# A change to a kernel

A Trainium2 kernel in Tile. Each change is traced through the code before it is run; then its result is given, and at the end why.

## The inputs

From the reference program:

~~~python
D_MODEL = 1024
BATCH = 1
SEQ = 512
DEPTH = 2
EPS = 1e-6
GLA_HEADS = 4
GLA_DK = 128
GLA_DV = 256
GLA_GATE_RANK = 16
GLA_GATE_TAU = 16.0
GLA_CHUNK = 64
GLA_PROJ = GLA_HEADS * (2 * GLA_DK + 2 * GLA_DV) + GLA_GATE_RANK
SWA_HEADS = 16
SWA_KV_HEADS = 4
SWA_GROUP = SWA_HEADS // SWA_KV_HEADS
SWA_HEAD_DIM = 64
SWA_WINDOW = 128
SWA_BLOCK = 128
ROT_DIM = SWA_HEAD_DIM // 4
ROPE_THETA = 500000.0
PEER_HEADS = 8
PEER_N_KEYS = 128
PEER_EXPERTS = PEER_N_KEYS * PEER_N_KEYS
PEER_TOPK = 16
PEER_QDIM = 256
PEER_BLOCK = 128
kernel_name = "yoco_gla_swa_sink_peer_block"
_drawn_inputs = setup_inputs
def setup_inputs(seed: int = 0) -> dict:
    key = jax.random.key(seed)
    ks = jax.random.split(key, 24)
    n_a = DEPTH // 2
    n_b = DEPTH - n_a
    D = D_MODEL
    f32 = jnp.float32
    def nrm(k, shape, scale):
        return jax.random.normal(k, shape, f32) * scale
    positions = (jax.random.randint(ks[2], (BATCH, 1), 0, 4096, dtype=jnp.int32)
                 + jnp.arange(SEQ, dtype=jnp.int32)[None, :])
    return {
        "x": nrm(ks[0], (BATCH, SEQ, D), 1.0),
        "c": nrm(ks[1], (BATCH, D), 1.0),
        "positions": positions,
        "mod_w": nrm(ks[3], (DEPTH, D, 6 * D), 0.5 * D ** -0.5),
        "mod_b": nrm(ks[4], (DEPTH, 6 * D), 0.02),
        "norm_g": 1.0 + nrm(ks[5], (DEPTH, 2, D), 0.02),
        "gla_w_in": nrm(ks[6], (n_a, D, GLA_PROJ), D ** -0.5),
        "gla_w_g2": nrm(ks[7], (n_a, GLA_GATE_RANK, GLA_HEADS * GLA_DK), GLA_GATE_RANK ** -0.5),
        "gla_b_g2": nrm(ks[8], (n_a, GLA_HEADS * GLA_DK), 0.1),
        "gla_norm_g": 1.0 + nrm(ks[9], (n_a, GLA_DV), 0.02),
        "gla_w_out": nrm(ks[10], (n_a, GLA_HEADS * GLA_DV, D), (GLA_HEADS * GLA_DV) ** -0.5),
        "kv_mod_w": nrm(ks[11], (D, 2 * D), 0.5 * D ** -0.5),
        "kv_mod_b": nrm(ks[12], (2 * D,), 0.02),
        "kv_norm_g": 1.0 + nrm(ks[13], (D,), 0.02),
        "kv_w": nrm(ks[14], (D, 2 * SWA_KV_HEADS * SWA_HEAD_DIM), D ** -0.5),
        "swa_w_q": nrm(ks[15], (n_b, D, SWA_HEADS * SWA_HEAD_DIM), D ** -0.5),
        "swa_sinks": nrm(ks[16], (n_b, SWA_HEADS), 0.5),
        "swa_w_out": nrm(ks[17], (n_b, SWA_HEADS * SWA_HEAD_DIM, D), (SWA_HEADS * SWA_HEAD_DIM) ** -0.5),
        "peer_w_q": nrm(ks[18], (DEPTH, D, PEER_HEADS * PEER_QDIM), D ** -0.5),
        "peer_subkeys": nrm(ks[19], (DEPTH, 2, PEER_N_KEYS, PEER_QDIM // 2), (PEER_QDIM // 2) ** -0.5),
        "peer_u": nrm(ks[20], (DEPTH, PEER_EXPERTS, D), D ** -0.5),
        "peer_v": nrm(ks[21], (DEPTH, PEER_EXPERTS, D), PEER_HEADS ** -0.5),
        "final_norm_g": 1.0 + nrm(ks[22], (D,), 0.02),
    }
def setup_inputs(seed=0):
    import zlib
    import numpy as np
    out = dict(_drawn_inputs(seed))
    spreads = {}
    factors = {'norm_g': 3.698,
     'gla_b_g2': 4.578,
     'gla_norm_g': 7.888,
     'kv_mod_b': 8.0,
     'kv_norm_g': 8.0,
     'swa_sinks': 64.0,
     'final_norm_g': 8.078}
    for name, (base, spread) in spreads.items():
        noise = np.random.default_rng([zlib.crc32(name.encode()), seed]).standard_normal(out[name].shape)
        drawn = base * np.exp(spread * noise) if base else spread * noise
        out[name] = __import__('jax').numpy.asarray(drawn.astype(out[name].dtype))
    for name, factor in factors.items():
        out[name] = (out[name] * factor).astype(out[name].dtype)
    return out
~~~

## The kernel

This version passes the check below. Parts that the changes do not touch are left out, as marked.

~~~python
import math
from contextlib import ExitStack, contextmanager
import concourse.bass as bass
import concourse.tile as tile
from concourse import mybir
from concourse.bass import ds, ts
from concourse.masks import make_identity
from concourse._compat import with_exitstack
F32 = mybir.dt.float32
F32R = mybir.dt.float32r
F16 = mybir.dt.float16
I32 = mybir.dt.int32
# ... lines 13 to 15 left out
AX = mybir.AxisListType
PSUM = bass.MemoryType.PSUM
P = 128
D = 1024
KT = 8
S = 512
NB = 4
EPS = 1e-6
HG = 4
DV = 256
CH = 64
NH = 8
NK = 128
TOPK = 16
# ... lines 30 to 34 left out
NBD = 3
TG = 16
OB = 2
NA = 16
GSC = 2.0 ** 14
PACE = [[1.0] * 16 + [2.25] * 16 + [2.9] * 64 + [3.5] * 32, [1.0] * 16 + [2.0] * 16 + [2.3] * 64 + [2.7] * 32]
@with_exitstack
def kernel_body(ctx, tc, x, c_col, pos, mod_w, mod_b, norm_g, w_in, w_gl, w_g2, b_g2, gla_ng, gla_wo,
                      kv_mod_w, kv_mod_b, kv_ng, kv_w, swa_wq, sinks, swa_wo, peer_wq, subk, peer_u, peer_v,
                      u_t, v_t, fin_g, out):
    nc = tc.nc
    const = ctx.enter_context(tc.tile_pool(name="const", bufs=1))
    mid = ctx.enter_context(tc.tile_pool(name="mid", bufs=1))
# ... lines 48 to 54 stand in the diff
            def __enter__(self):
                self.save = tc.cur_priority
                tc.cur_priority = marks.get(base, base)
            def __exit__(self, *a):
                marks[base] = tc.cur_priority
                tc.cur_priority = self.save
        return _Prio()
    def cload(ap, shape, name, dt=F32):
        t = const.tile(shape, dt, tag=name, name=name)
        nc.sync.dma_start(t, ap)
        return t
    ident = const.tile([P, P], F32, tag="ident", name="ident")
    make_identity(nc, ident)
# ... lines 68 to 71 left out
    starts = const.tile([P, 16, TOPK], F16, tag="starts", name="starts")
    for j in range(16):
        nc.gpsimd.memset(starts[:, j, :], float(STARTS[j]))
    iob = const.tile([P, NK, TG], F16, tag="iob", name="iob")
    nc.gpsimd.iota(iob, [[1, NK], [0, TG]], base=0, channel_multiplier=0, allow_small_or_imprecise_dtypes=True)
    c_sb = cload(c_col, [P, KT], "c_sb")
    cs = const.tile([P, KT], F32, tag="cs", name="cs")
    nc.scalar.activation(cs, c_sb, AF.Silu)
    ng_sb = cload(norm_g, [P, 2, 2, KT], "ng_sb")
    modb_sb = cload(mod_b, [P, 2, 48], "modb_sb")
    kvmb_sb = cload(kv_mod_b, [P, 16], "kvmb_sb")
    kvng_sb = cload(kv_ng, [P, KT], "kvng_sb")
    grow = [dram.tile([1, D], F32, name=f"grow{l}", tag=f"grow{l}") for l in range(2)]
# ... lines 85 to 90 stand in the diff
        r = []
        for kt in range(0, KT, n):
            t = pool.tile([P, n, 512], F32, tag=tag, name="w", bufs=bufs)
            nc.sync.dma_start(t, ap[kt // 4, :, kt % 4:kt % 4 + n, :])
            r.append(t)
        return lambda kt: r[kt // n][:, kt % n, :]
    def gemv(env, w_ap, ch0, nchunk, b_sb, r):
        for ch in range(ch0, ch0 + nchunk):
            acc = env.tmp.tile([P, 512], F32, tag=env.t2k, name="gacc", bufs=2)
            w = stream_w(env, w_ap[ch])
            nc.vector.tensor_scalar_mul(acc, w(0), cs[:, 0:1])
            for kt in range(1, KT):
                nc.vector.scalar_tensor_tensor(acc, w(kt), cs[:, kt:kt + 1], acc, op0=ALU.mult, op1=ALU.add)
            with tc.high_priority():
                col = ps_tile(env, "tr")
                for q in range(4):
                    nc.tensor.matmul(col[:, q:q + 1], acc[:, ts(q, P)], ones1, start=True, stop=True)
                nc.vector.tensor_tensor(r[:, ts(ch, 4)], col[:, 0:4], b_sb[:, ts(ch, 4)], op=ALU.add)
    def mod_scale(sc, g, name):
        a = const.tile([P, KT], F32, tag=name, name=name)
        nc.vector.scalar_tensor_tensor(a, sc, 1.0, g, op0=ALU.add, op1=ALU.mult)
        return a
    def rstd_of(env, src, n, scr):
        ss = env.small.tile([P, 1], F32, tag="ss", name="ss")
        nc.scalar.activation(scr, src, AF.Square, accum_out=ss)
        sd = env.small.tile([P, 1], F32, tag="sd", name="sd")
        nc.scalar.activation(sd, ss, AF.Sqrt, bias=epsb, scale=1.0 / n)
# ... lines 118 to 124 stand in the diff
        for half in range(2):
# ... lines 126 to 135 stand in the diff
            for q in range(4):
                nc.tensor.transpose(pt[:, ts(q, P)], src[:, ts(half * 4 + q, P)], ident)
            nc.scalar.copy(dst[:, ts(half, 4), :], pt.rearrange("p (k t) -> p k t", t=P))
    def bcast_half(env, col, half, dst):
        pt = ps_tile(env, "tr")
        for q in range(4):
            kt = half * 4 + q
            nc.tensor.matmul(pt[:, ts(q, P)], col[:, kt:kt + 1].to_broadcast([P, P]), ident, start=True, stop=True)
        nc.scalar.copy(dst, pt)
    def gated_add(env, X, half, y, gate):
        t = env.tmp.tile([P, 512], F32, tag=env.t2k, name="ga")
        nc.vector.tensor_tensor(t, y, gate, op=ALU.mult)
        nc.vector.tensor_tensor(X[:, ts(half, 512)], X[:, ts(half, 512)], t, op=ALU.add)
    def rope_tables():
# ... lines 150 to 163 left out
        for lsb in (2.0 ** -4, 2.0 ** -11, 2.0 ** -18):
            v = math.floor(rest / lsb) * lsb
            pieces.append(v)
            rest -= v
        pieces.append(rest)
        k = const.tile([P, NB, 8], F32, tag="kk", name="kk")
        nc.vector.tensor_scalar(k, ang, 1.0 / two_pi, magic, op0=ALU.mult, op1=ALU.add)
        nc.vector.tensor_scalar_add(k, k, -magic)
        for v in pieces:
            nc.vector.scalar_tensor_tensor(ang, k, -v, ang, op0=ALU.mult, op1=ALU.add)
# ... lines 174 to 185 left out
    def rope(env, t, nh, b):
        v = t.rearrange("p (h d) -> p h d", d=64)
        x1, x2 = v[:, :, 0:8], v[:, :, 8:16]
        cb = co[:, b, :].unsqueeze(1).to_broadcast([P, nh, 8])
        sb = sn[:, b, :].unsqueeze(1).to_broadcast([P, nh, 8])
        r = [env.small.tile([P, nh, 8], F32, tag=f"rope{i}", name=f"rope{i}", bufs=1) for i in range(4)]
        for o, a, m in ((r[0], x1, cb), (r[1], x2, sb), (r[2], x2, cb), (r[3], x1, sb)):
            nc.vector.tensor_tensor(o, a, m, op=ALU.mult)
        nc.vector.tensor_tensor(x1, r[0], r[1], op=ALU.subtract)
        nc.vector.tensor_tensor(x2, r[2], r[3], op=ALU.add)
# ... lines 196 to 199 left out
        pool, n, bufs = env.w3
        for kt in range(0, KT, n):
# ... lines 202 to 215 left out
    def gla(mod, mod_first, mod_more, finish):
        left = ExitStack()
        gq = left.enter_context(tc.tile_pool(name="gq", bufs=1, reuse_waits="tile"))
        def mm_tile():
            return ps_tile(env, "mm")
        qt = gq.tile([P, HG, S], F32, name="qt")
# ... lines 222 to 234 left out
        with tc.tile_pool(name="gla", bufs=1, reuse_waits="tile") as gp1, \
                tc.tile_pool(name="glaps", bufs=1, space=PSUM, reuse_waits="tile") as gps:
# ... lines 237 to 243 left out
            for b in range(NB):
                xt = gp1.tile([P, D], F32, tag="xt", name="xt", bufs=2)
                nc.sync.dma_start(xt, x[ts(b, P), :])
                xn = gp1.tile([P, D], F32, tag="xn", name="xn")
                r = rstd_of(env, xt, D, xn)
                nc.vector.tensor_scalar_mul(xn, xt, r)
                for half in range(2):
                    pt = ps_tile(env, "tr")
# ... lines 252 to 254 left out
            A, B = mod_first()
# ... lines 256 to 293 left out
            for h in range(HG):
                pl = ps_tile(env, "tr")
                nc.tensor.matmul(pl, wg2[:, ts(h, P)], glT, start=True, stop=True)
                nc.scalar.activation(Z[:, h, :], pl, AF.Identity, bias=bg2[:, h:h + 1])
            nc.scalar.activation(AZ, Z, AF.Abs)
            nc.scalar.activation(AZ, AZ, AF.Exp, scale=-1.0)
            nc.scalar.activation(AZ, AZ, AF.Ln, bias=1.0)
            for h in range(HG):
                z, az = Z[:, h, :], AZ[:, h, :]
                nc.vector.scalar_tensor_tensor(z, z, 0.0, az, op0=ALU.min, op1=ALU.subtract)
                nc.vector.tensor_scalar_mul(z, z, 1.0 / 16.0)
                bT = gp1.tile([P, S], F32, name="bT")
                nc.vector.tensor_tensor_scan(bT, seg, z, 0.0, op0=ALU.mult, op1=ALU.add)
                b3 = bT.rearrange("p (c t) -> p c t", t=CH)
                nc.scalar.activation(az, bT, AF.Exp)
                nc.vector.tensor_tensor(qt[:, h, :], qt[:, h, :], az, op=ALU.mult)
                nc.vector.tensor_copy(dec[:, h, :], az.rearrange("p (c t) -> p c t", t=CH)[:, :, CH - 1])
                dl = gp1.tile([P, S], F32, name="dl")
                nc.vector.tensor_tensor(dl.rearrange("p (c t) -> p c t", t=CH),
                                        b3[:, :, CH - 1:CH].to_broadcast([P, S // CH, CH]), b3, op=ALU.subtract)
                nc.scalar.activation(dl, dl, AF.Exp)
                nc.vector.tensor_tensor(dl, kt_[:, h, :], dl, op=ALU.mult)
                nc.scalar.activation(bT, bT, AF.Exp, scale=-1.0)
                nc.vector.tensor_tensor(kt_[:, h, :], kt_[:, h, :], bT, op=ALU.mult)
                pt = ps_tile(env, "tr")
                for b in range(NB):
                    nc.tensor.transpose(pt[:, ts(b, P)], dl[:, ts(b, P)], ident)
                nc.scalar.copy(kd[:, :, h, :], pt.rearrange("p (b t) -> p b t", b=NB))
            for ch in range(2, 6):
                pvs = [mm_tile() for _ in range(NB)]
                for kt, wh, wl in split_w(env, w_in[ch]):
                    for b in range(NB):
                        mm3k(pvs[b], kt, hHg[:, kt, ts(b, P)], hLg[:, kt, ts(b, P)], wh, wl)
                for b, pv in enumerate(pvs):
                    if ch < 4:
                        nc.scalar.copy(V[:, b, ts(ch - 2, 512)], pv)
                    else:
                        nc.scalar.activation(SG[:, b, ts(ch - 4, 512)], pv, AF.Silu)
            mod_more()
        with tc.tile_pool(name="gla2", bufs=1, reuse_waits="tile") as g2, \
                tc.tile_pool(name="glaps2", bufs=1, space=PSUM, reuse_waits="tile") as gps:
            env = Env()
            env.psum = {"tr": (gps, "tr", 1), "mm": (gps, "mm", 2)}
            env.rpsum = {"mm": (gps, "rA", 1), "sc": (gps, "rA", 1), "tr": (gps, "rT", 1)}
            env.tmp, env.t2k, env.small, env.big, env.xn = g2, "t2k", g2, g2, "O"
            env.w = (g2, "wo", 2, 3)
            gate = g2.tile([P, D], F32, tag="gate", name="gate")
            for half in range(2):
                bcast_half(env, mod[:, 16:24], half, gate[:, ts(half, 512)])
            for b in range(NB):
                O = g2.tile([P, D], F32, name="O")
                for h in range(HG):
                    po = gps.tile([P, DV], F32, tag="po", name="po")
                    psc = mm_tile()
                    nc.tensor.matmul(psc[:, :P], kt_[:, h, ts(b, P)], qt[:, h, ts(b, P)], start=True, stop=True)
                    sc = scT[h % 2]
                    nc.vector.copy_predicated(sc, mask, psc[:, :P])
                    for i in range(2):
                        lo = b * P + i * CH
                        hs = slice(i * CH, (i + 1) * CH)
                        nc.tensor.matmul(po[hs, :], sc[hs, hs], V[hs, b, ts(h, DV)], start=True, stop=False)
                        nc.tensor.matmul(po[hs, :], qt[:, h, lo:lo + CH], st[:, h, :], start=False, stop=True)
                        pss = mm_tile()
                        nc.tensor.matmul(pss[:, :DV], kd[hs, b, h, :], V[hs, b, ts(h, DV)], start=True, stop=True)
                        nc.vector.scalar_tensor_tensor(st[:, h, :], st[:, h, :], dec[:, h, 2 * b + i:2 * b + i + 1],
                                                       pss[:, :DV], op0=ALU.mult, op1=ALU.add)
                    scr = g2.tile([P, DV], F32, name="scr")
                    r = rstd_of(env, po, DV, scr)
                    nc.vector.scalar_tensor_tensor(O[:, ts(h, DV)], po, r, SG[:, b, ts(h, DV)], op0=ALU.mult,
                                                   op1=ALU.mult)
                oT = g2.tile([P, KT, P], F32, name="oT")
                for half in range(2):
                    pt = ps_tile(env, "tr")
                    for q in range(4):
                        nc.tensor.transpose(pt[:, ts(q, P)], O[:, ts(half * 4 + q, P)], ident)
                    for q in range(4):
                        nc.scalar.mul(oT[:, half * 4 + q, :], pt[:, ts(q, P)], ng[:, q % 2:q % 2 + 1])
                xt = g2.tile([P, D], F32, tag="xt", name="xt2")
                nc.sync.dma_start(xt, x[ts(b, P), :])
                for ch in range(2):
                    w = stream_w(env, gla_wo[ch])
                    py = mm_tile()
                    for kt in range(KT):
                        nc.tensor.matmul(py, oT[:, kt, :], w(kt), start=kt == 0, stop=kt == KT - 1)
                    gated_add(env, xt, ch, py, gate[:, ts(ch, 512)])
                finish(env, g2, b, xt)
        left.close()
    def topk16(pool, sets, n):
        rest = [pool.tile([P, n], F32, tag=f"s2_{n}", name="s2", bufs=len(sets)) for _ in sets]
# ... lines 383 to 392 left out
    def lookup(pool, key, codes, table, name):
        eq = pool.tile([P, 16, NH, TOPK], F16, tag="eq", name="eq")
        k4 = key.rearrange("p (h k) -> p h k", k=TOPK).unsqueeze(1).to_broadcast([P, 16, NH, TOPK])
        nc.vector.tensor_tensor(eq, codes.unsqueeze(2).to_broadcast([P, 16, NH, TOPK]), k4, op=ALU.is_equal)
        nc.vector.tensor_tensor(eq, eq, table, op=ALU.mult)
        n = 8
        while n > 1:
            nc.vector.tensor_tensor(eq[:, 0:n], eq[:, 0:n], eq[:, n:2 * n], op=ALU.add)
            n //= 2
        o = pool.tile([P, NH * TOPK], F32, tag=name, name=name)
        e = eq.rearrange("p j h k -> p j (h k)")
        nc.vector.tensor_tensor(o, e[:, 0, :], e[:, 1, :], op=ALU.add)
        return o
    def route(pool, v16, i16):
# ... lines 407 to 417 stand in the diff
            n = ROWS[a]
            nc.vector.tensor_tensor(cand[:, :, o:o + n], v4[:, :, 1, 0:n],
                                    v4[:, :, 0, a:a + 1].to_broadcast([P, NH, n]), op=ALU.add)
            o += n
        nc.vector.tensor_tensor(cand[:, :, o:o + 8], v4[:, :, 0, 8:16],
                                v4[:, :, 1, 0:1].to_broadcast([P, NH, 8]), op=ALU.add)
        cv = pool.tile([P, NH, TOPK], F32, tag="cv", name="cv")
        ci = pool.tile([P, NH, TOPK], U32, tag="ci", name="ci")
        for h4 in range(0, NH, 4):
            topk16(pool, [(cand[:, h, :], cv[:, h, :], ci[:, h, :]) for h in range(h4, h4 + 4)], NCAND)
        cif = pool.tile([P, NH * TOPK], F16, tag="cif", name="cif")
        nc.vector.tensor_copy(cif, ci.rearrange("p h k -> p (h k)"))
        row = pool.tile([P, NH * TOPK], F16, tag="row", name="row")
        nc.vector.tensor_scalar(row, cif, float(STARTS[1]), float(STARTS[1]), op0=ALU.is_ge, op1=ALU.mult)
        for s0, s1 in zip(STARTS[1:7], STARTS[2:8]):
            t = pool.tile([P, NH * TOPK], F16, tag="rowt", name="rowt", bufs=2)
            nc.vector.tensor_scalar(t, cif, float(s1), float(s1 - s0), op0=ALU.is_ge, op1=ALU.mult)
            nc.vector.tensor_tensor(row, row, t, op=ALU.add)
        t = pool.tile([P, NH * TOPK], F16, tag="rowt", name="rowt", bufs=2)
# ... lines 437 to 444 stand in the diff
        sm = pool.tile([P, NH], F32, tag="sm", name="sm")
        nc.vector.tensor_reduce(sm, g, AX.X, ALU.add)
        rs = pool.tile([P, NH], F32, tag="rsm", name="rsm")
        nc.vector.reciprocal(rs, sm)
        nc.vector.tensor_tensor(g, g, rs.unsqueeze(2).to_broadcast([P, NH, TOPK]), op=ALU.mult)
        return g, i1, i2
    def route_front(env, l, hT, rp):
        v16 = rp.tile([P, 16, TOPK], F32, tag="v16", name="v16")
        i16 = rp.tile([P, 16, TOPK], U32, tag="i16", name="i16")
        wpool, wtag, _, wbufs = env.w
        for ch in range(4):
            pq = ps_tile(env, "mm")
            for q in range(4):
                w = wpool.tile([P, KT, P], F32, tag=wtag, name="w", bufs=wbufs)
                nc.sync.dma_start(w, peer_wq[l, ch * 4 + q])
                for kt in range(KT):
                    nc.tensor.matmul(pq[:, ts(q, P)], w[:, kt, :], hT[:, kt, :], start=kt == 0, stop=kt == KT - 1)
            qq = env.big.tile([P, 512], F32, tag=env.qq, name="qq")
            nc.scalar.copy(qq, pq)
            psc = ps_tile(env, "sc")
            for q in range(4):
                nc.tensor.matmul(psc[:, ts(q, P)], qq[:, ts(q, P)], sk_sb[l][:, q % 2, :], start=True, stop=True)
            sc = env.tmp.tile([P, 512], F32, tag=env.t2k, name="scg", bufs=env.scb)
            nc.scalar.copy(sc, psc)
            topk16(rp, [(sc[:, ts(q, P)], v16[:, ch * 4 + q, :], i16[:, ch * 4 + q, :]) for q in range(4)], NK)
        return route(rp, v16, i16)
    def route_block(env, l, b, hT, rp):
        g, i1, i2 = route_front(env, l, hT, rp)
        sl = ts(b - 1, P)
        pt = ps_tile(env, "tr")
        for q, t in enumerate((i1, i2, g.rearrange("p h k -> p (h k)"))):
            nc.tensor.transpose(pt[:, ts(q, P)], t, ident)
        nc.scalar.copy(i1T[:, sl], pt[:, 0:P])
        nc.scalar.copy(i2T[:, sl], pt[:, P:2 * P])
        gT = rp.tile([P, P], F32, tag="gT", name="gT")
        nc.scalar.mul(gT, pt[:, 2 * P:3 * P], GSC)
        nc.vector.tensor_copy(ghl[:, 0, sl], gT)
        nc.vector.tensor_tensor(ghl[:, 1, sl], gT, ghl[:, 0, sl], op=ALU.subtract)
    def dense(l, yps, obase):
        Y = []
        first = []
        with tc.tile_pool(name="dna", bufs=1, reuse_waits="tile") as da, \
                tc.tile_pool(name="dnb", bufs=1, reuse_waits="tile") as dp, \
                tc.tile_pool(name="dns", bufs=1, reuse_waits="tile") as ds_:
# ... lines 489 to 492 left out
            def group(qt, t16):
                if qt == 0:
                    pm = yps.tile([P, 16, 32], F32, tag=f"y{t16 % 3}{t16 // 3 % 2}", name="pm0")
                else:
                    pm = psa.tile([P, 16, 32], F32, tag="pm", name="pmb")
# ... lines 498 to 519 left out
            def act(i, out):
# ... lines 521 to 524 left out
                pa = psa.tile([P, 512], F32, tag="pa", name="pa")
# ... lines 526 to 543 left out
            def stage2(i, VH, VL, WH, WL):
                for b in range(NBD):
# ... lines 546 to 554 left out
            Y += [[yps.tile([P, 512], F32, tag=f"y{b}{h}", name="Y") for h in range(2)] for b in range(NBD)]
# ... lines 556 to 568 left out
                cur = nxt
        return Y, first
    def dense_end(fp, Y, gcol, X):
        gate = fp.tile([P, D], F32, tag="gate", name="gate")
        env = Env()
        env.psum = {"tr": (psa, "pa", 1)}
        env.tmp, env.t2k = fp, "t2k"
        for h in range(2):
            bcast_half(env, gcol, h, gate[:, ts(h, 512)])
        for b in range(NBD):
            nc.sync.dma_start(X[b], xs[b + 1])
# ... lines 580 to 586 stand in the diff
            gt = env.tmp.tile([P, 512], F32, tag=env.t2k, name="gt")
            bcast_half(env, gcol, h, gt)
            nc.sync.dma_start(grow[l][:, ts(h, 512)], gt[0:1, :])
        return ht
    def gather_sel(env, l, hT, rp):
        g, i1, i2 = route_front(env, l, hT, rp)
        nc.vector.scalar_tensor_tensor(i2, i1, float(NK), i2, op0=ALU.mult, op1=ALU.add)
        if l:
            nc.vector.tensor_scalar_add(i2, i2, float(l * NE))
        ei = mid.tile([P, NH * TOPK], I32, tag="ei", name="ei")
        nc.vector.tensor_copy(ei, i2)
        gk = mid.tile([P, NH * TOPK], F32, tag="gk", name="gk")
        nc.vector.tensor_copy(gk, g.rearrange("p h k -> p (h k)"))
        return ei, gk
    def gather_back(l, at, ht, ei, gk):
        steps = []
        for c, n in enumerate(PACE[l]):
            done = int(sum(PACE[l][:c]) + n)
            steps += [c] * (done - len(steps))
        steps += [NK - 1] * (2 * NH * TOPK - len(steps))
        def row(name):
            return gb.tile([P, D], F32, tag="gw", name=name, bufs=4)
        def fetch(table, i):
            u = row("gu")
            nc.gpsimd.indirect_dma_start(out=u, out_offset=None, in_=table,
# ... lines 612 to 614 left out
        for i in range(NH * TOPK):
            u = fetch(peer_u, i)
            with tc.issue_after(at[steps[i]].ins):
                nc.vector.scalar_tensor_tensor(u, u, 1.0, ht, op0=ALU.mult, op1=ALU.mult, accum_out=a[:, i:i + 1])
        nc.scalar.activation(a, a, AF.Gelu)
        nc.vector.tensor_tensor(a, a, gk, op=ALU.mult)
        y = mid.tile([P, D], F32, tag="gY", name="yg")
        for i in range(NH * TOPK):
            u = fetch(peer_v, i)
            with tc.issue_after(at[steps[NH * TOPK + i]].ins):
                if i == 0:
                    nc.vector.tensor_scalar_mul(y, u, a[:, 0:1])
                else:
                    nc.vector.scalar_tensor_tensor(y, u, a[:, i:i + 1], y, op0=ALU.mult, op1=ALU.add)
        gt = row("gt")
        nc.sync.dma_start(gt, grow[l].partition_broadcast(P))
        X = row("gx")
        nc.sync.dma_start(X, xs[0])
        nc.vector.tensor_tensor(y, y, gt, op=ALU.mult)
        nc.vector.tensor_tensor(y, y, X, op=ALU.add)
        if l == 0:
            nc.sync.dma_start(xs[0], y)
        else:
            fg, o = row("gfg"), row("gfo")
            nc.sync.dma_start(fg, fin_g.partition_broadcast(P))
            genv.small = gb
            r = rstd_of(genv, y, D, o)
            nc.vector.scalar_tensor_tensor(o, y, r, fg, op0=ALU.mult, op1=ALU.mult)
            nc.sync.dma_start(out[ts(0, P), :], o)
    def final(env, X, b):
        fg = env.big.tile([P, D], F32, tag=env.fg, name="fg", bufs=env.fgb)
        nc.sync.dma_start(fg, fin_g.partition_broadcast(P))
        o = env.big.tile([P, D], F32, tag=env.xn, name="fo")
        r = rstd_of(env, X, D, o)
        nc.vector.scalar_tensor_tensor(o, X, r, fg, op0=ALU.mult, op1=ALU.mult)
        nc.sync.dma_start(out[ts(b, P), :], o)
    def kv_finish(env, b, pk, KT_out, V_out):
        kk = env.tmp.tile([P, 512], F32, tag=env.t2k, name="kk")
        nc.scalar.copy(kk[:, :256], pk[:, :256])
        nc.scalar.copy(V_out, pk[:, 256:])
        rope(env, kk[:, :256], 4, b)
        pt = ps_tile(env, "tr")
# ... lines 657 to 737 stand in the diff
            w = stream_w(env, swa_wo[ch])
            py = ps_tile(env, "mm")
            for kt in range(KT):
                nc.tensor.matmul(py, oT[:, kt, :], w(kt), start=kt == 0, stop=kt == KT - 1)
            gated_add(env, X0, ch, py, gt)
# ... lines 743 to 775 stand in the diff
                for kt in range(KT):
# ... lines 777 to 803 stand in the diff
                peer_h(env, b, XD[b - 1], A4, B4, hT)
                with prio(rbase):
                    route_block(renv, 1, b, hT, sr)
    co, sn = rope_tables()
    snk = const.tile([P, 16], F32, tag="snk", name="snk")
    nc.sync.dma_start(snk, sinks.partition_broadcast(P))
    msk = const.tile([P, 2 * P], F32, tag="msk", name="msk")
    nc.gpsimd.memset(msk, 0.0)
    nc.gpsimd.affine_select(out=msk[:, 0:P], in_=msk[:, 0:P], compare_op=ALU.is_gt, fill=-1.0e30, base=0,
                            pattern=[[1, P]], channel_multiplier=-1)
    nc.gpsimd.affine_select(out=msk[:, P:], in_=msk[:, P:], compare_op=ALU.is_ge, fill=-1.0e30, base=0,
# ... lines 815 to 818 left out
    i1T = mid.tile([P, TD], F16, tag="i1T", name="i1T")
    i2T = mid.tile([P, TD], F16, tag="i2T", name="i2T")
    ghl = mid.tile([P, 2, TD], F16, tag="ghl", name="ghl")
    hH = mid.tile([P, KT, TD], F32R, tag="hH", name="hH")
    hL = mid.tile([P, KT, TD], F32R, tag="hL", name="hL")
    a0 = mid.tile([P, NH * TOPK], F32, tag="a0", name="a0")
    K0 = mid.tile([P, 2, P], F32, tag="K0", name="K0")
    V0 = mid.tile([P, 256], F32, tag="V0", name="V0")
    sk_sb = [cload(subk[l], [P, 2, NK], f"sk{l}") for l in range(2)]
    penv = Env()
    penv.psum = {"tr": (psa, "pa", 1)}
    pro = tc.tile_pool(name="pro", bufs=1, side="right", reuse_waits="tile")
    pp = pro.__enter__()
    penv.tmp, penv.t2k = pp, "gacc"
    penv.w = (pp, "gw", 2, 3)
# ... lines 834 to 837 left out
    def mod_more():
        gemv(penv, mod_w[0], 4, 8, modb_sb[:, 0, :], m0)
        cols["A2"] = mod_scale(m0[:, 32:40], ng_sb[:, 0, 1, :], "A2")
        with prio(R0 + 500_000):
            gemv(penv, kv_mod_w, 0, 4, kvmb_sb, mk)
            gemv(penv, mod_w[1], 0, 12, modb_sb[:, 1, :], m1)
            cols["Ak"] = mod_scale(mk[:, 8:16], kvng_sb, "Ak")
# ... lines 845 to 847 left out
    def fin0(env, pool, b, xt):
        nc.sync.dma_start(xs[b], xt)
        hT = pool.tile([P, KT, P], F32, tag="hTd", name="hTd", bufs=2)
        renv = Env()
        renv.psum, renv.tmp, renv.t2k, renv.big, renv.qq, renv.w = env.rpsum, pool, "rsc", pool, "qq", (pool, "w", 2, 3)
        renv.scb = 4
        if b == 0:
            ht = gather_front(env, pool, 0, xt, hT, m0[:, 40:48], cols["A2"], m0[:, 24:32])
            with prio(R0):
                gs.append((ht, *gather_sel(renv, 0, hT, pool)))
        else:
            peer_h(env, b, xt, cols["A2"], m0[:, 24:32], hT)
            with prio(R0):
                route_block(renv, 0, b, hT, pool)
    R0, D0, SW, R1, D1, GG = (i * 1_000_000 for i in (1, 2, 3, 4, 5, 100))
    G1 = D0 - 500_000
    gla(m0, mod_first, mod_more, fin0)
    pro.__exit__(None, None, None)
# ... lines 866 to 872 stand in the diff
    def g_pool():
        with tc.tile_pool(name="gf", bufs=1, side="right", reuse_waits="tile") as gf:
            genv.tmp, genv.t2k, genv.small, genv.big = gf, "t2k", gf, gf
            yield gf
    def ypool():
        return tc.tile_pool(name="dnps", bufs=1, space=PSUM, reuse_waits="tile")
    def xd_tiles(pool):
        return [pool.tile([P, D], F32, tag=f"XD{b}", name="XD") for b in range(NBD)]
    yctx = ExitStack()
    with prio(D0):
        Y, at = dense(0, yctx.enter_context(ypool()), D0 + 500_000)
    with prio(GG):
        gather_back(0, at, *gs[0])
    with prio(G1):
        with tc.tile_pool(name="fill", bufs=1, side="right", reuse_waits="tile") as fill:
            fill.tile([P, 16, TD], F32, tag="fill", name="fill")
            with g_pool() as gf:
                X0 = g_attn(gf, m1, Ak, mk[:, 0:8], A3, m1[:, 0:8])
                hT = gf.tile([P, KT, P], F32, tag="gB", name="hTg")
                ht = gather_front(genv, gf, 1, X0, hT, m1[:, 40:48], A4, m1[:, 24:32])
                gs.append((ht, *gather_sel(genv, 1, hT, gf)))
    with prio(SW), tc.tile_pool(name="xd", bufs=1, reuse_waits="tile") as xd:
        XD = xd_tiles(xd)
        with tc.tile_pool(name="fe", bufs=1, reuse_waits="tile") as fe:
            dense_end(fe, Y, m0[:, 40:48], XD)
        yctx.close()
        swa_d(m1, Ak, mk[:, 0:8], A3, m1[:, 0:8], A4, m1[:, 24:32], XD, R1)
    with prio(D1):
        Y, at = dense(1, ctx.enter_context(ypool()), D1 + 500_000)
        with prio(GG):
            gather_back(1, at, *gs[1])
        with tc.tile_pool(name="fe", bufs=1, reuse_waits="tile") as fe:
            XD = xd_tiles(fe)
            dense_end(fe, Y, m1[:, 40:48], XD)
            env = Env()
            env.small, env.big, env.xn, env.fg, env.fgb = fe, fe, "fo", "fg", 1
            for b in range(NBD):
                final(env, XD[b], b + 1)
# ... lines 911 to 955 left out
def kernel(**inputs):
# ... lines 957 to 960 left out
    for name, a in layouts(inputs).items():
        arrays[f"in_{name}"] = a
        args.append(nc.dram_tensor(f"in_{name}", a.shape, mybir.dt.from_np(a.dtype), kind="ExternalInput").ap())
    args.append(nc.dram_tensor("out_0", (S, D), F32, kind="ExternalOutput").ap())
# ... lines 965 to 968 left out
~~~

## The check

Each version is built for the chip and then run in the instruction-level simulator with its race detector on. The run must end, and the outputs must be finite and agree with the reference within bounds. A version can fail by a data race, a semaphore race, a deadlock, NaN or inf, wrong values, a read of memory that it has not written, or a refusal by the build. The simulator fills memory that was never written with NaN and refuses most reads of bytes that still belong to an earlier tile. Tile gives a tile its slot at its first write; tiles of one tag take their slots in the order in which the code first writes them, while other ready work may be reordered; a deadlock over slots is found when the kernel is built. The race detector takes semaphore waits and drains, with what follows from them, as order. Queue order serves between TensorE's matmuls and transposes, except in the row-tile case below; on another engine it does not order a compute instruction's write after an earlier compute instruction's read, whatever the distance. It also counts as data races, when nothing orders them, two engines on one PSUM bank and 32-partition quadrant, reads included; two matmuls from different row tiles of one tiling mode into one bank and quadrant; and two Pool instructions in which different Q7 cores both read or both write the same 16 partitions, the cores being counted from each operand's start partition. A wait on an engine's compute instruction covers its earlier compute instructions. Most reads of SBUF or PSUM bytes last written under another tensor's name are refused, padding included.

## Change 1, to the kernel above

~~~diff
--- before.py
+++ after.py
@@ -48,7 +48,7 @@
     dram = ctx.enter_context(tc.tile_pool(name="dram", bufs=1, space=bass.MemoryType.DRAM))
     psa = ctx.enter_context(tc.tile_pool(name="psa", bufs=1, space=PSUM))
     class Env:
-        pass
+        turn = 0
     marks = {}
     def prio(base):
         class _Prio:
@@ -85,6 +85,9 @@
     xs = [dram.tile([P, D], F32, name=f"xs{b}", tag=f"xs{b}") for b in range(NB)]
     def ps_tile(env, kind):
         pool, tag, bufs = env.psum[kind]
+        if not isinstance(tag, str):
+            pool, tag, bufs = tag[env.turn % len(tag)]
+            env.turn += 1
         return pool.tile([P, 512], F32, tag=tag, name=f"ps_{kind}", bufs=bufs)
     def stream_w(env, ap):
         pool, tag, n, bufs = env.w
@@ -118,7 +121,7 @@
         r = env.small.tile([P, 1], F32, tag="rs", name="rs")
         nc.vector.reciprocal(r, sd)
         return r
-    def modulate_T(env, X, A, B, hT):
+    def modulate_T(env, X, *mods):
         xn = env.big.tile([P, D], F32, tag=env.xn, name="xn")
         r = rstd_of(env, X, D, xn)
         nc.vector.tensor_scalar_mul(xn, X, r)
@@ -126,10 +129,15 @@
             pt = ps_tile(env, "tr")
             for q in range(4):
                 nc.tensor.transpose(pt[:, ts(q, P)], xn[:, ts(half * 4 + q, P)], ident)
-            for q in range(4):
-                kt = half * 4 + q
-                nc.scalar.activation(hT[:, kt, :], pt[:, ts(q, P)], AF.Identity, bias=B[:, kt:kt + 1],
-                                     scale=A[:, kt:kt + 1])
+            for m, (A, B, hT) in enumerate(mods):
+                for q in range(4):
+                    kt = half * 4 + q
+                    if m:
+                        nc.vector.tensor_scalar(hT[:, kt, :], pt[:, ts(q, P)], A[:, kt:kt + 1], B[:, kt:kt + 1],
+                                                op0=ALU.mult, op1=ALU.add)
+                    else:
+                        nc.scalar.activation(hT[:, kt, :], pt[:, ts(q, P)], AF.Identity, bias=B[:, kt:kt + 1],
+                                             scale=A[:, kt:kt + 1])
     def transpose8(env, src, dst):
         for half in range(2):
             pt = ps_tile(env, "tr")
@@ -407,11 +415,13 @@
         v4 = v16.rearrange("p (h two) k -> p h two k", two=2)
         fi = pool.tile([P, 2, TOPK, NH], F16, tag="fi", name="fi")
         nc.vector.tensor_copy(fi, i16.rearrange("p (h two) k -> p two k h", two=2))
+        def table(vals):
+            tab = pool.tile([P, 16, NH, TOPK], F16, tag="tab", name="tab")
+            nc.scalar.copy(tab, vals.unsqueeze(3).to_broadcast([P, 16, NH, TOPK]))
+            return tab
         tabs = []
         for e in range(2):
-            tab = pool.tile([P, 16, NH, TOPK], F16, tag=f"tab{e}", name="tab")
-            nc.scalar.copy(tab, fi[:, e].unsqueeze(3).to_broadcast([P, 16, NH, TOPK]))
-            tabs.append(tab)
+            tabs.append(lambda e=e: table(fi[:, e]))
         cand = pool.tile([P, NH, NCAND], F32, tag="cand", name="cand")
         o = 0
         for a in range(8):
@@ -437,8 +447,8 @@
         nc.vector.scalar_tensor_tensor(t, cif, float(STARTS[8]), cif, op0=ALU.is_ge, op1=ALU.mult)
         nc.vector.tensor_tensor(row, row, t, op=ALU.max)
         nc.vector.tensor_tensor(cif, cif, row, op=ALU.subtract)
-        i1 = lookup(pool, row, starts, tabs[0], "i1")
-        i2 = lookup(pool, cif, iob[:, 0:16, :], tabs[1], "i2")
+        i1 = lookup(pool, row, starts, tabs[0](), "i1")
+        i2 = lookup(pool, cif, iob[:, 0:16, :], tabs[1](), "i2")
         g = pool.tile([P, NH, TOPK], F32, tag="g", name="g")
         nc.vector.tensor_tensor(g, cv, cv[:, :, 0:1].to_broadcast([P, NH, TOPK]), op=ALU.subtract)
         nc.scalar.activation(g, g, AF.Exp)
@@ -580,7 +590,7 @@
             for h in range(2):
                 gated_add(env, X[b], h, Y[b][h], gate[:, ts(h, 512)])
     def gather_front(env, rp, l, X, hT, gcol, A, B):
-        modulate_T(env, X, A, B, hT)
+        modulate_T(env, X, (A, B, hT))
         ht = mid.tile([P, D], F32, tag="gY", name="htg")
         transpose8(env, hT.rearrange("p k t -> p (k t)"), ht.rearrange("p (k t) -> p k t", t=P))
         for h in range(2):
@@ -657,81 +667,80 @@
         for i in range(2):
             nc.tensor.transpose(pt[:, ts(i, P)], kk[:, ts(i, P)], ident)
         nc.scalar.copy(KT_out, pt[:, :256].rearrange("p (i t) -> p i t", i=2))
-    def swa_core(env, b, Q, kv):
+    def swa_core(env, b, kp, Q, kv, oT):
         mts = [b - 1, b] if b else [b]
         W = len(mts) * P
         lo = 2 * P - W
-        qT = env.big.tile([P, KT, P], F32, tag=env.qt, name="qTs", bufs=env.qtb)
-        transpose8(env, Q, qT)
-        oT = env.oT()
-        for kp in range(2):
-            SC = env.big.tile([P, 4, 2, W], F32, tag=env.sc, name="SC")
-            nt = 512 // W
-            for tp in range(4 // nt):
-                for i in range(2):
-                    pp = ps_tile(env, "mm" if i else "mm2")
-                    for e in range(nt):
-                        for mi, mt in enumerate(mts):
-                            nc.tensor.matmul(pp[:, e * W + mi * P:e * W + (mi + 1) * P],
-                                             qT[ts(i, 64), kp * 4 + nt * tp + e, :], kv(mt)[0][ts(i, 64), kp, :],
-                                             start=True, stop=True)
-                    nc.vector.scalar_tensor_tensor(SC[:, ts(tp, nt), i, :], pp.rearrange("p (e m) -> p e m", e=nt),
-                                                   64 ** -0.5, msk[:, lo:].unsqueeze(1).to_broadcast([P, nt, W]),
-                                                   op0=ALU.mult, op1=ALU.add)
-            S8 = SC.rearrange("p t i m -> p (t i) m")
-            sk8 = snk[:, ts(kp, 8)]
-            mx = env.small.tile([P, 8], F32, tag="mx", name="mx")
-            nc.vector.tensor_reduce(mx, S8, AX.X, ALU.max)
-            nc.vector.tensor_tensor(mx, mx, sk8, op=ALU.max)
-            es = env.small.tile([P, 8], F32, tag="es", name="es")
-            nc.vector.tensor_tensor(es, sk8, mx, op=ALU.subtract)
-            nc.scalar.activation(es, es, AF.Exp)
-            nm = env.small.tile([P, 8], F32, tag="nm", name="nm")
-            nc.vector.tensor_scalar_mul(nm, mx, -1.0)
-            den = env.small.tile([P, 8], F32, tag="den", name="den")
-            for h in range(8):
-                nc.scalar.activation(S8[:, h, :], S8[:, h, :], AF.Exp, bias=nm[:, h:h + 1],
-                                     accum_out=den[:, h:h + 1])
-            nc.vector.tensor_tensor(den, den, es, op=ALU.add)
-            nc.vector.reciprocal(den, den)
-            nc.vector.tensor_tensor(S8, S8, den.unsqueeze(2).to_broadcast([P, 8, W]), op=ALU.mult)
-            pT = env.big.tile([P, 2, len(mts), 512], F32, tag=env.pT, name="pT")
+        qT = env.big.tile([P, 4, P], F32, tag=env.qt, name="qTs", bufs=env.qtb)
+        pt = ps_tile(env, "tr")
+        for q in range(4):
+            nc.tensor.transpose(pt[:, ts(q, P)], Q[:, ts(q, P)], ident)
+        nc.scalar.copy(qT, pt.rearrange("p (k t) -> p k t", t=P))
+        SC = env.big.tile([P, 4, 2, W], F32, tag=env.sc, name="SC", bufs=env.scs)
+        nt = 512 // W
+        for tp in range(4 // nt):
             for i in range(2):
-                for mi in range(len(mts)):
-                    pt = ps_tile(env, "tr")
-                    for j in range(4):
-                        nc.tensor.transpose(pt[:, ts(j, P)], SC[:, j, i, ts(mi, P)], ident)
-                    nc.scalar.copy(pT[:, i, mi, :], pt)
-            po = ps_tile(env, "po")
-            for i in range(2):
-                for mi, mt in enumerate(mts):
-                    nc.tensor.matmul(po[ts(i, 64), :], kv(mt)[1][:, ts(kp * 2 + i, 64)], pT[:, i, mi, :],
-                                     start=mi == 0, stop=mi == len(mts) - 1)
-            nc.scalar.copy(oT[:, ts(kp, 4), :], po.rearrange("p (k t) -> p k t", t=P))
-        return oT
+                pp = ps_tile(env, "pp")
+                for e in range(nt):
+                    for mi, mt in enumerate(mts):
+                        nc.tensor.matmul(pp[:, e * W + mi * P:e * W + (mi + 1) * P],
+                                         qT[ts(i, 64), nt * tp + e, :], kv(mt)[0][ts(i, 64), kp, :],
+                                         start=True, stop=True)
+                nc.vector.scalar_tensor_tensor(SC[:, ts(tp, nt), i, :], pp.rearrange("p (e m) -> p e m", e=nt),
+                                               64 ** -0.5, msk[:, lo:].unsqueeze(1).to_broadcast([P, nt, W]),
+                                               op0=ALU.mult, op1=ALU.add)
+        S8 = SC.rearrange("p t i m -> p (t i) m")
+        sk8 = snk[:, ts(kp, 8)]
+        mx = env.small.tile([P, 8], F32, tag="mx", name="mx", bufs=env.scs)
+        nc.vector.tensor_reduce(mx, S8, AX.X, ALU.max)
+        nc.vector.tensor_tensor(mx, mx, sk8, op=ALU.max)
+        es = env.small.tile([P, 8], F32, tag="es", name="es", bufs=env.scs)
+        nc.vector.tensor_tensor(es, sk8, mx, op=ALU.subtract)
+        nc.scalar.activation(es, es, AF.Exp)
+        nm = env.small.tile([P, 8], F32, tag="nm", name="nm", bufs=env.scs)
+        nc.vector.tensor_scalar_mul(nm, mx, -1.0)
+        den = env.small.tile([P, 8], F32, tag="den", name="den", bufs=env.scs)
+        for h in range(8):
+            nc.scalar.activation(S8[:, h, :], S8[:, h, :], AF.Exp, bias=nm[:, h:h + 1], accum_out=den[:, h:h + 1])
+        nc.vector.tensor_tensor(den, den, es, op=ALU.add)
+        nc.vector.reciprocal(den, den)
+        nc.vector.tensor_tensor(S8, S8, den.unsqueeze(2).to_broadcast([P, 8, W]), op=ALU.mult)
+        pT = env.big.tile([P, 2, len(mts), 512], F32, tag=env.pT, name="pT", bufs=env.scs)
+        for i in range(2):
+            for mi in range(len(mts)):
+                pt = ps_tile(env, "tr")
+                for j in range(4):
+                    nc.tensor.transpose(pt[:, ts(j, P)], SC[:, j, i, ts(mi, P)], ident)
+                nc.scalar.copy(pT[:, i, mi, :], pt)
+        po = ps_tile(env, "po")
+        for i in range(2):
+            for mi, mt in enumerate(mts):
+                nc.tensor.matmul(po[ts(i, 64), :], kv(mt)[1][:, ts(kp * 2 + i, 64)], pT[:, i, mi, :],
+                                 start=mi == 0, stop=mi == len(mts) - 1)
+        nc.scalar.copy(oT[:, ts(kp, 4), :], po.rearrange("p (k t) -> p k t", t=P))
     def g_attn(gp, mod, Ak, Bk, A, B):
         env = genv
         X0 = gp.tile([P, D], F32, tag="gX", name="X0")
         nc.sync.dma_start(X0, xs[0])
         hT = gp.tile([P, KT, P], F32, tag="gB", name="hTk")
-        modulate_T(env, X0, Ak, Bk, hT)
+        hTq = gp.tile([P, KT, P], F32, tag="gD", name="hTq")
+        modulate_T(env, X0, (Ak, Bk, hT), (A, B, hTq))
         w = stream_w(env, kv_w)
         pk = ps_tile(env, "mm")
         for kt in range(KT):
             nc.tensor.matmul(pk, hT[:, kt, :], w(kt), start=kt == 0, stop=kt == KT - 1)
         kv_finish(env, 0, pk, K0, V0)
-        hT = gp.tile([P, KT, P], F32, tag="gB", name="hTq")
-        modulate_T(env, X0, A, B, hT)
         Q = gp.tile([P, D], F32, tag="gC", name="Qg")
         for ch in range(2):
             w = stream_w(env, swa_wq[ch])
             pq = ps_tile(env, "mm")
             for kt in range(KT):
-                nc.tensor.matmul(pq, hT[:, kt, :], w(kt), start=kt == 0, stop=kt == KT - 1)
+                nc.tensor.matmul(pq, hTq[:, kt, :], w(kt), start=kt == 0, stop=kt == KT - 1)
             nc.scalar.copy(Q[:, ts(ch, 512)], pq)
         rope(env, Q, 16, 0)
-        env.oT = lambda: gp.tile([P, KT, P], F32, tag="gD", name="oTg")
-        oT = swa_core(env, 0, Q, lambda mt: (K0, V0))
+        oT = gp.tile([P, KT, P], F32, tag="gD", name="oTg")
+        for kp in range(2):
+            swa_core(env, 0, kp, Q[:, ts(kp, 512)], lambda mt: (K0, V0), oT)
         for ch in range(2):
             gt = gp.tile([P, 512], F32, tag="gate", name="gt1")
             bcast_half(env, mod[:, 16:24], ch, gt)
@@ -743,33 +752,30 @@
         nc.sync.dma_start(xs[0], X0)
         return X0
     def peer_h(env, b, X, A, B, hT):
-        modulate_T(env, X, A, B, hT)
+        modulate_T(env, X, (A, B, hT))
         split_rows(hT, hH[:, :, ts(b - 1, P)], hL[:, :, ts(b - 1, P)])
         return hT
     def swa_d(mod, Ak, Bk, A, B, A4, B4, XD, rbase):
         with tc.tile_pool(name="sd", bufs=1, reuse_waits="tile") as sp, \
-                tc.tile_pool(name="sr", bufs=1, reuse_waits="tile") as sr, \
+                tc.tile_pool(name="sr", bufs=1, side="right", reuse_waits="tile") as sr, \
                 tc.tile_pool(name="sdps", bufs=1, space=PSUM, reuse_waits="tile") as sps:
             env = Env()
-            env.psum = {"tr": (sps, "tr", 1), "mm": (sps, "mm", 3), "mm2": (sps, "mm", 3), "po": (sps, "mm", 3)}
+            env.psum = {"mm": (sps, "mm", 3), "po": (sps, "rA", 1),
+                        "tr": (None, ((sps, "tr", 1), (sps, "rT", 1)), None),
+                        "pp": (None, ((psa, "pa", 1), (psa, "pm", 1)), None)}
             env.tmp, env.t2k, env.small, env.big = sp, "t2k", sp, sp
-            env.xn, env.qt, env.sc, env.pT = "xn", "h4k", "SC", "pT"
+            env.xn, env.qt, env.sc, env.pT, env.qtb, env.scs = "xn", "qT", "SC", "pT", 3, 2
             env.w = (sp, "w", 2, 3)
             renv = Env()
-            renv.psum = {"mm": (sps, "rA", 1), "sc": (sps, "rA", 1), "tr": (sps, "rT", 1)}
-            renv.tmp, renv.t2k, renv.big, renv.qq, renv.scb = sr, "rsc", sr, "qq", 4
+            renv.psum = {"mm": (sps, "rA", 1), "sc": (sps, "rT", 1), "tr": (sps, "rT", 1)}
+            renv.tmp, renv.t2k, renv.big, renv.qq, renv.scb = sr, "rsc", sr, "qq", 2
             renv.w = (sr, "w", 2, 3)
             KD = [sp.tile([P, 2, P], F32, tag=f"KD{b}", name="KD") for b in range(NBD)]
             VD = [sp.tile([P, 256], F32, tag=f"VD{b}", name="VD") for b in range(NBD)]
             def kv(mt):
                 return (K0, V0) if mt == 0 else (KD[mt - 1], VD[mt - 1])
             def h4k(name):
-                return sp.tile([P, KT, P], F32, tag="h4k", name=name, bufs=3)
-            def heads(Am, Bm):
-                r = [h4k("hTs") for _ in range(NBD)]
-                for b in range(NBD):
-                    modulate_T(env, XD[b], Am, Bm, r[b])
-                return r
+                return sp.tile([P, KT, P], F32, tag="h4k", name=name, bufs=6)
             def project(hTs, ap):
                 w = stream_w(env, ap)
                 pqs = [ps_tile(env, "mm") for _ in range(NBD)]
@@ -777,27 +783,32 @@
                     for b in range(NBD):
                         nc.tensor.matmul(pqs[b], hTs[b][:, kt, :], w(kt), start=kt == 0, stop=kt == KT - 1)
                 return pqs
-            env.qtb = 3
-            env.oT = lambda: h4k("oTs")
-            hTs = heads(Ak, Bk)
-            for b, pk in enumerate(project(hTs, kv_w)):
+            hk = [h4k("hTk") for _ in range(NBD)]
+            hq = [h4k("hTq") for _ in range(NBD)]
+            for b in range(NBD):
+                modulate_T(env, XD[b], (Ak, Bk, hk[b]), (A, B, hq[b]))
+            for b, pk in enumerate(project(hk, kv_w)):
                 kv_finish(env, b + 1, pk, KD[b], VD[b])
-            hTs = heads(A, B)
-            Q = [sp.tile([P, D], F32, tag=f"Q{b}", name="Q") for b in range(NBD)]
-            for ch in range(2):
-                for b, pq in enumerate(project(hTs, swa_wq[ch])):
-                    nc.scalar.copy(Q[b][:, ts(ch, 512)], pq)
             gate = sp.tile([P, D], F32, tag="gate", name="gate")
             for h in range(2):
                 bcast_half(env, mod[:, 16:24], h, gate[:, ts(h, 512)])
+            oT = []
+            for kp in range(2):
+                Q = []
+                for b, pq in enumerate(project(hq, swa_wq[kp])):
+                    Q.append(sp.tile([P, 512], F32, tag="Q", name="Q", bufs=3))
+                    nc.scalar.copy(Q[b], pq)
+                    rope(env, Q[b], 8, b + 1)
+                for b in range(NBD):
+                    if kp == 0:
+                        oT.append(h4k("oTs"))
+                    swa_core(env, b + 1, kp, Q[b], kv, oT[b])
             for b in range(1, NB):
-                rope(env, Q[b - 1], 16, b)
-                oT = swa_core(env, b, Q[b - 1], kv)
                 for ch in range(2):
                     w = stream_w(env, swa_wo[ch])
                     py = ps_tile(env, "mm")
                     for kt in range(KT):
-                        nc.tensor.matmul(py, oT[:, kt, :], w(kt), start=kt == 0, stop=kt == KT - 1)
+                        nc.tensor.matmul(py, oT[b - 1][:, kt, :], w(kt), start=kt == 0, stop=kt == KT - 1)
                     gated_add(env, XD[b - 1], ch, py, gate[:, ts(ch, 512)])
                 nc.sync.dma_start(xs[b], XD[b - 1])
                 hT = h4k("hTd")
@@ -866,7 +877,8 @@
     A2, Ak, A3, A4 = (cols[k] for k in ("A2", "Ak", "A3", "A4"))
     gb = ctx.enter_context(tc.tile_pool(name="gb", bufs=1, side="right", reuse_waits="tile"))
     genv = Env()
-    genv.psum = {k: (psa, "pm", 1) for k in ("tr", "mm", "mm2", "po", "sc")}
+    genv.psum = {k: (psa, "pm", 1) for k in ("tr", "mm", "pp", "po", "sc")}
+    genv.scs = 1
     genv.xn, genv.qt, genv.sc, genv.pT, genv.qq = "gA", "gB", "gA", "gC", "gA"
     genv.w, genv.qtb, genv.scb = (gb, "gw", 2, 4), 1, 1
     @contextmanager
~~~

### Trace

1. Hunks in order.
- `Env.turn = 0`, and `ps_tile` rotates over a tuple of (pool, tag, bufs).
- `modulate_T` takes several (A, B, hT) sets. The first is evacuated on ScalarE, later ones on VectorE, from one PSUM tile.
- `route`: tags `tab0`, `tab1` become one tag `tab`, filled lazily by lambdas.
- `gather_front`, `peer_h`: new call form.
- `swa_core`: one `kp` per call, `qT` of [P,4,P], `oT` passed in, `bufs=env.scs` on SC, mx, es, nm, den and pT, kind `pp`.
- `g_attn`: `hTq` under tag `gD`, and two `swa_core` calls on halves of Q.
- `swa_d`: `sr` on the right, new PSUM map, `h4k` 6 buffers, Q halves, loops regrouped.
- `genv`: kind `pp`, `scs = 1`.

2. `ps_tile`. The tuple kinds exist only in `swa_d`'s `env`: `tr` is `sps.tr`/`sps.rT`, `pp` is `psa.pa`/`psa.pm`. For `genv`, every kind is the string tag `pm` with one buffer, so the new branch is not entered. Banks in `swa_d`: mm 3, rA 1, tr 1, rT 1 gives 6, plus psa's pa and pm gives 8. That equals the eight banks per partition.

3. `modulate_T`. Does the VectorE read of `pt` race with the ScalarE read on the same bank? Tile serializes accesses of two engines to one bank of a tensor. The operands are one PSUM tensor input and two [P,1] fp32 scalars, with an SBUF output, which is legal. The arithmetic is x*A+B, as in the activation. This closes.

4. `route`. Tag `tab` has one buffer. In order: `tabs[0]()` fills it, `lookup` reads it into `eq`, then `tabs[1]()` is evaluated as an argument of the second call, after the first lookup has been traced. The first table has no later reader. `e=e` binds the index. Values agree with the old ones.

5. `swa_core` indices. Old `qT[:, kp*4 + nt*tp + e]` came from Q column block kp*4+...; the new code is given Q[:, kp*512:(kp+1)*512] and transposes its four blocks. For kp=1, tp=1, e=1, W=256: new block 3 is old block 7. `oT[:, ts(kp, 4), :]` is unchanged. In `swa_d`, `rope(env, Q[b], 8, b + 1)` covers 8 heads of 64 in 512 columns at the same block number. This agrees.

6. Row tiles. i=0 uses partitions 0:64 of `qT` and i=1 uses 64:128, so two row tiles exist. Each i has its own `pp` tile; consecutive turns give pa then pm. A tag's next tile waits for the `scalar_tensor_tensor` that read the earlier one, and that read followed its matmuls. In `genv` both use `pm` with one buffer, with the same intervening read. No conflict.

7. `g_attn`, tag `gD`. `hTq` is read by the two Q projections; `oTg` is first written by kp=0's last copy, after them. No later reader of `hTq` exists. Closed for `gD`.

8. `g_attn`, tag `gC`. Which tiles share it? `Q = gp.tile([P, D], F32, tag="gC", name="Qg")`, and through `genv.xn, genv.qt, genv.sc, genv.pT, genv.qq = "gA", "gB", "gA", "gC", "gA"` also `pT = env.big.tile(..., tag=env.pT, ..., bufs=env.scs)`, where `env.big` is `gf`, the same pool as `gp`. The buffers are 1 by the pool and 1 by `genv.scs = 1`. So Q and pT have one slot between them.
Formerly `transpose8(env, Q, qT)` read all 1024 columns before any pT write, so Q was finished by then. Now, by hand:
- kp=0: four transposes read Q[:, 0:512], then SC, softmax, then `nc.scalar.copy(pT[:, i, mi, :], pt)` is pT's first write and needs the slot.
- kp=1: `nc.tensor.transpose(pt[:, ts(q, P)], Q[:, ts(q, P)], ident)` reads Q[:, 512:1024].
Q's release depends on all its accessors, including the kp=1 transposes, which are later in the code than pT's first write.

9. Could the scheduler lift the kp=1 transposes ahead of that write? Their destination is `ps_tile(env, "tr")`, tag `pm`, one buffer. Tiles of that tag are first written in code order. Before them come kp=0's q tile, its pp tiles (W=128, nt=4, so two), two pT transposes' `pt` (i=0, i=1) and `po`. The i=0 `pt` is released only after its copy into pT. The chain is: copy to pT waits for the release of Q; that release waits for the kp=1 transposes; these wait for `pm`; `pm` waits for the i=0 `pt` tile; that tile waits for the copy to pT. This is a closed cycle, independent of priorities. The other work, at other priorities, cannot release either slot.

10. `gB` in `genv`: `hTk`, then `qT` for kp=0, `qT` for kp=1, then `hTg`, each finished in code before the next. `gA` in `g_attn`: xn, SC kp=0, SC kp=1. SC kp=0 is last read by the pT transposes, before SC kp=1 is written. Only `gC` has overlapping lives.

11. `swa_d`. `h4k`: 3 hk + 3 hq fill six slots; the three `oTs` take the hk slots, freed after `project(hk, kv_w)`; `hTd` takes hq slots freed after the kp=1 projection. Q: three buffers, each read before kp=1 overwrites. pT is a separate tag from Q here. `rA`: every `po` stands before the route's `pq` in the code. `rT`: env's rotation and renv's `sc`, `tr` tiles each end before the next. No cycle there.

12. Space. In `swa_d`, mainly h4k, SC, pT and qT add space, while Q, rsc and tab shrink. Pools at the other end of SBUF and left-out tags prevent a total; nothing printed shows an overflow.

13. Weighing. The indices, PSUM banks and new operands hold up. The single fault is Q's life in `gC` extending past pT's first write, since Q is now read in halves. It occurs on every schedule, and a deadlock over slots is found at build time, before any numbers can exist. A space refusal remains a lesser possibility. The forecast is a deadlock reported while building block 0's attention in `g_attn`.

Verdict before the run: it deadlocks (chance of passing: 3 in 100).

### Result

The version deadlocked.

~~~text
DeadlockException: Deadlock detected!
Tile w_17799 (needed by I-17800, InstDMACopy from kernel.py::97) is waiting for a slot of tag 'gw' of pool 'gb' (bufs=4); all of that tag's slots are held by w_17772, w_17774, w_17776, w_17778.
Tile ps_tr_17698 (needed by I-17699, InstMatmult from kernel.py::713) is waiting for a slot of tag 'pm' of pool 'psa' (bufs=1); all of that tag's slots are held by ps_tr_17692.
Tile pT_17691 (needed by I-17697, InstTensorCopy from kernel.py::714) is waiting for a slot of tag 'gC' of pool 'gf' (bufs=1); all of that tag's slots are held by Qg_17603.
If the tiles on a line above must be live at the same time, raise bufs= for their tag or give some of them another tag.
  line 977, in kernel: with tile.TileContext(nc) as tc:
~~~

## Trying a fix

Steps 8 and 9 found it: pT_17691 waits on Qg_17603 in gC, and ps_tr_17698 behind ps_tr_17692 in pm; the gw line, w_17799, is likely downstream. pT must leave Q's slot; gB needs no space, because each qT is finished before pT.

~~~diff
--- before.py
+++ after.py
@@ -880,5 +880,5 @@
     genv.psum = {k: (psa, "pm", 1) for k in ("tr", "mm", "pp", "po", "sc")}
     genv.scs = 1
-    genv.xn, genv.qt, genv.sc, genv.pT, genv.qq = "gA", "gB", "gA", "gC", "gA"
+    genv.xn, genv.qt, genv.sc, genv.pT, genv.qq = "gA", "gB", "gA", "gB", "gA"
     genv.w, genv.qtb, genv.scb = (gb, "gw", 2, 4), 1, 1
     @contextmanager
~~~

Tag gB now holds hTk, qT, pT, qT, pT, hTg, and each is last read before the next is first written, so Q can stay in gC through both halves. The pT tile takes 4 KiB per partition, as hTk does, so gB does not grow. The remaining risk is swa_d: its h4k, SC, pT and qT buffers add space against partly unseen pools, and its shared PSUM tags are untested. The patch should pass. Chance of passing: 82 in 100.

The patched version passed the check.

The run confirms that moving `pT` to `gB` cures the fault for the check, and that the space feared for `swa_d` fits; the patched version was not run on a chip. It gives up no overlap: the scores behind each `pT` already need their `qT`, and the next `qT` already waits in `pm` behind `po`. The rest of the change stays, and `swa_d` already gives `pT` its own tag.

## Why change 1 failed

The deciding rule is that a slot stays held until its tile's last use and that tiles of one tag are first written in code order. Before the change the same two tiles shared `gC` safely, because `transpose8(env, Q, qT)` read all of `Q` before any `pT` write.

On a chip. The build stops while the instructions are being ordered, so no program exists and nothing reaches a chip.

The trace in hindsight. The forecast was right, and steps 8 and 9 decided it.

Step 6 is false in "consecutive turns give pa then pm". `env.turn` is shared with kind `tr`. Eleven turns precede the first `swa_core` in `swa_d` (6 + 3 + 2), and each call takes 1 + 4 + 4 = 9. Counting turns from 0, the first call's `pp` tiles start at turn 12, on `pa`; the second's start at turn 21, on `pm`. The two `i` tiles still fall in different banks, so its closing holds.

Step 12 could not total the space because of left-out sizes. The first build stopped before any value was computed; the patched version passed, so the space suffices and the values agree with the reference within the bounds.

To carry over. When a helper that consumed a whole tile at once is split into passes over its parts, check every tag that the helper writes for sharing with that tile, because the later pass now keeps it live across the earlier pass's writes.
